# A change to a kernel

A Trainium2 kernel in raw Bass. Each change is traced through the code before it is run; then its result is given, and at the end why.

## The inputs

From the reference program:

~~~python
D_MODEL = 1024
BATCH = 1
SEQ = 256
DEPTH = 1
N_HEADS = 8
HEAD_DIM = 64
ATTN_WIDTH = N_HEADS * HEAD_DIM
ROPE_THETA = 10000.0
MOBA_BLOCK = 256
MOBA_TOPK = 3
Q_CHUNK = 64
SSM_GROUP_SIZE = 16
SSM_GROUPS = 32
SSM_WIDTH = SSM_GROUPS * SSM_GROUP_SIZE
SSM_STATE = 64
DT_MIN = 0.001
DT_MAX = 0.1
IN_WIDTH = SSM_WIDTH + 3 * ATTN_WIDTH + 2 * D_MODEL
N_EXPERTS = 32
TOP_K = 4
D_FF = D_MODEL
SWIGLU_ALPHA = 1.702
SWIGLU_LIMIT = 7.0
MOE_BLOCK = 128
NORM_EPS = 1e-6
NEG_INF = -1e30
DEPTH_2 = 2
NEG_INF_2 = -1e30
TINY = 1e-30
D_FF_2 = 2816
Q_BLOCK = 128
MLA_HEADS = 8
MLA_NOPE = 64
MLA_ROPE = 32
MLA_V = 64
MLA_Q_LORA = 256
MLA_KV_LORA = 128
GLA_HEADS = 4
GLA_DK = 64
GLA_DV = 128
GLA_GATE_RANK = 16
GLA_GATE_TAU = 16.0
GLA_CHUNK = 64
NSA_HEADS = 16
NSA_KV_GROUPS = 4
NSA_HEAD_DIM = 64
NSA_CMP_LEN = 32
NSA_CMP_STRIDE = 16
NSA_CMP_HIDDEN = 128
NSA_SEL_LEN = 64
NSA_TOP_N = 16
NSA_WINDOW = 512
NSA_Q_BLOCK = 64
NSA_FORCE_SCORE = 1e4
HY_IN = sum(HY_SPLITS)
def setup_inputs(seed=0):
    out = dict(first_inputs(seed))
    for name, value in second_inputs(seed + 1).items():
        if name != "x":
            out[name + "_2"] = value
    return out
def setup_inputs(seed=0):
    import zlib
    import numpy as np
    out = dict(_drawn_inputs(seed))
    spreads = {}
    factors = {'ffn_post_g': 3.179,
     'ssm_lam_re': 200.0,
     'b_gate': 8.0,
     'b_up': 8.0,
     'b_down': 8.0,
     'ffn_norm_2': 3.745,
     'mix_norm_2': 3.271,
     'mla_q_norm_2': 8.0,
     'mla_kv_norm_2': 8.0,
     'gla_b_a_2': 3.35,
     'gla_out_norm_2': 7.688,
     'nsa_pos_k_2': 21.42,
     'final_norm_2': 22.846,
     'nsa_pos_v_2': 23.142,
     'ssm_c_re': 4.657}
    for name, (base, spread) in spreads.items():
        noise = np.random.default_rng([zlib.crc32(name.encode()), seed]).standard_normal(out[name].shape)
        drawn = base * np.exp(spread * noise) if base else spread * noise
        out[name] = jnp.asarray(drawn.astype(out[name].dtype))
    for name, factor in factors.items():
        out[name] = (out[name] * factor).astype(out[name].dtype)
    return out
~~~

## The kernel

This version passes the check below. Parts that the changes do not touch are left out, as marked.

~~~python
from contextlib import ExitStack
import numpy as np
import concourse.bass as bass
from concourse import mybir
F32 = mybir.dt.float32
F32R = mybir.dt.float32r
BF16 = mybir.dt.bfloat16
I32 = mybir.dt.int32
ALU = mybir.AluOpType
ACT = mybir.ActivationFunctionType
AX_X = mybir.AxisListType.X
P = 128
S = 256
# ... lines 14 to 18 left out
TINY = 1e-30
E = 32
# ... lines 21 to 44 left out
FFN_POS = {m: p for p, m in enumerate(FFN_DOWNS)}
# ... lines 46 to 89 left out
PARAM_AT, PARAM_W = offsets(PARAMS)
CONST_AT, CONST_W = offsets(CONSTS)
ANGLE_AT, ANGLE_W = offsets([(n, w) for n, _, _, w in ANGLES])
# ... lines 93 to 96 left out
SIGNALS = """small_loaded step_dve step_act step_pool
# ... lines 98 to 101 left out
 heads_T heads_T_act heads_T_dve score_ready negmax exp_done p_norm pT_ready pT_copied o_ready o_copied
# ... lines 103 to 114 left out
ROUTER_PE = {n: i + 1 for i, n in enumerate(["folded 0", "folded 1", "router_ready", "places_ready 1", "places_ready 2", "order_sum", "weights_T", "sorted_sum"])}
ROUTER_DVE = {n: i + 1 for i, n in enumerate(["folded_read 0", "folded_read 1", "chosen", "router_in", "keys_ready", "order_ready", "weights_ready", "flag_ready", "weights_T_done", "sorted_done"])}
class Steps:
    def __init__(self, engine, sem):
        self.engine, self.sem, self.n = engine, sem, 0
    def mark(self, instruction):
        instruction.then_inc(self.sem, 1)
        self.n += 1
        return instruction
    def wait(self, at=None):
        self.engine.wait_ge(self.sem, self.n if at is None else at)
# ... lines 126 to 131 left out
        self.src, self.lo, self.width, self.slot, self.at, self.free, self.sem, self.landed = src, lo, width, slot, at, free, sem, landed
class Batch:
    def __init__(self, q, k, v, out, low=None, first=True, last=True, gate=None, cmp=None):
        self.q, self.k, self.v, self.out, self.low, self.first, self.last, self.gate, self.cmp = q, k, v, out, low, first, last, gate, cmp
        self.n = self.pair = self.first_n = self.first_pair = None
def plan_ring(sig):
# ... lines 138 to 188 left out
    before = list(order)
# ... lines 190 to 230 left out
    for at, j in enumerate(NSA_ORDER):
# ... lines 232 to 238 left out
def par(k, name, a=None, b=None):
    lo, hi = PARAM_AT[name]
    return k["params"][:, lo + (a or 0):(lo + b if b is not None else hi)]
def con(k, name, a=None, b=None):
    lo, hi = CONST_AT[name]
    return k["consts"][:, lo + (a or 0):(lo + b if b is not None else hi)]
def spread(ap, n):
    return ap.unsqueeze(1).to_broadcast([ap.shape[0], n, ap.shape[1]])
def spread_last(ap, n):
    return ap.unsqueeze(2).to_broadcast([ap.shape[0], ap.shape[1], n])
# ... lines 249 to 252 left out
def cond_vector(k, dve):
# ... lines 254 to 256 left out
    k["vs"].mark(dve.tensor_tensor(k["cond"][:, KT:2 * KT], k["cond"][:, 0:KT], k["cond"][:, 2 * KT:3 * KT], ALU.mult))
    k["vs"].mark(dve.memset(k["one_row"][:, :], 1.0))
    k["vs"].mark(dve.memset(k["quarter"][:, :], float(np.float32(TURN * 0.25))))
    for i, value in enumerate((ROUND, -ROUND)):
# ... lines 261 to 265 left out
def ada_tensor(k, pe, j):
# ... lines 267 to 269 left out
    bank = k["ps"][(4, 0, 1)[g]]
    pe.wait_ge(k["landed"][it.slot], it.landed)
    for kk, kt in enumerate(ADA_PARTS[part]):
        for c in range(4):
            at = kk * ADA_GROUP + c * 512
            mm = pe.matmul(bank[32 * c:32 * c + 32, :], k["cond"][:, KT + kt:KT + kt + 1].to_broadcast([P, 32]), k["ring"][it.slot][:, at:at + 512], start=kt == 0, stop=kt == KT - 1)
    mm.then_inc(s["ada_ready"], 1)
def ada_step_tensor(k, pe, i):
# ... lines 278 to 280 left out
    bank = k["ps"][g]
    pe.wait_ge(it.sem, it.landed)
    for c in range(4):
        at = it.at + c * 512
        mm = pe.matmul(bank[32 * c:32 * c + 32, :], k["cond"][:, KT + kt:KT + kt + 1].to_broadcast([P, 32]), k["ring"][it.slot][:, at:at + 512], start=kt == 0, stop=kt == KT - 1)
    mm.then_inc(s["ada_ready"], 1)
def ada_vector(k, dve, g):
    s, vs = k["sig"], k["vs"]
# ... lines 289 to 294 left out
    r, bank = k["ada_r"][:, g, :], k["ps"][(4, 0, 1)[g]]
# ... lines 296 to 300 left out
    if plus:
        lo, hi = plus
        vs.mark(dve.scalar_tensor_tensor(out=r[lo:hi, :], in0=r[lo:hi, :], scalar=1.0, in1=gain[lo:hi, :], op0=ALU.add, op1=ALU.mult))
    if times:
        lo, hi = times
        vs.mark(dve.tensor_tensor(r[lo:hi, :], r[lo:hi, :], gain[lo:hi, :], ALU.mult))
# ... lines 307 to 324 left out
def ada_wide_tensor(k, pe, i):
# ... lines 326 to 330 left out
    sel = con(k, "ident")[:, 32 * c:32 * c + 1].to_broadcast([P, P])
# ... lines 332 to 338 left out
def angles_vector(k, dve):
    s = k["sig"]
    vs = k["vs"]
# ... lines 342 to 344 left out
    for name, col, freq, w in ANGLES:
        lo, hi = ANGLE_AT[name]
        vs.mark(dve.tensor_scalar(ang[:, lo:hi], con(k, freq), k["posf"][:, col:col + 1], None, ALU.mult))
# ... lines 348 to 357 left out
        vs.mark(dve.scalar_tensor_tensor(out=ang, in0=turns, scalar=-part, in1=ang, op0=ALU.mult, op1=ALU.add))
# ... lines 359 to 389 left out
def token_scale_vector(k, dve, i):
# ... lines 391 to 394 left out
    dve.reciprocal(k["ss"][:, 4:6], k["ss"][:, 2:4]).then_inc(s["xn_ready"], 2)
# ... lines 396 to 436 left out
def norm_rows_vector(k, dve, i):
    s = k["sig"]
    vs = k["vs"]
# ... lines 440 to 442 left out
    vs.mark(dve.reciprocal(k["ss"][:, 4:6], k["ss"][:, 2:4]))
# ... lines 444 to 471 left out
        bank = k["ps"][banks[u % len(banks)]][:, 0:d.shape[1]]
# ... lines 473 to 481 left out
def rows_read_scalar(k, act, dsts, j):
    s = k["sig"]
    for t, done in enumerate((s["proj_act"], s["proj_dve"])):
# ... lines 485 to 550 left out
def rope_rotate(eng, steps, dst, src, nh, half, cos, sin, tmp):
# ... lines 552 to 554 left out
    lo, hi = src[:, :, 0:half], src[:, :, half:2 * half]
    steps.mark(eng.tensor_tensor(a, lo, cb, ALU.mult))
    steps.mark(eng.tensor_tensor(b, hi, sb, ALU.mult))
    steps.mark(eng.tensor_tensor(c, hi, cb, ALU.mult))
# ... lines 559 to 563 left out
def angle(k, table, name, p=P):
    lo, hi = ANGLE_AT[name]
    return table[0:p, lo:hi]
def ssm_prep_vector(k, dve):
    s, vs, w = k["sig"], k["vs"], k["ssm_small"]
# ... lines 569 to 591 left out
def ssm_mix_vector(k, dve):
    s, vs, w = k["sig"], k["vs"], k["ssm_small"]
# ... lines 594 to 608 left out
    vs.mark(dve.reciprocal(t3, t2))
# ... lines 610 to 630 left out
    vs = k["vs"]
# ... lines 632 to 659 left out
    s, vs = k["sig"], k["vs"]
# ... lines 661 to 666 left out
        vs.mark(dve.scalar_tensor_tensor(out=a[:, jj, :], in0=time, scalar=ssm_state(k, 6, q * SSM_Q + jj), in1=b[:, jj, :], op0=ALU.mult, op1=ALU.subtract))
    vs.wait()
    for jj in range(SSM_Q):
        vs.mark(dve.scalar_tensor_tensor(out=a[:, jj, :], in0=time, scalar=ssm_state(k, 7, q * SSM_Q + jj), in1=a[:, jj, :], op0=ALU.mult, op1=ALU.add))
# ... lines 671 to 698 left out
    s, vs = k["sig"], k["vs"]
# ... lines 700 to 709 left out
    s, vs = k["sig"], k["vs"]
# ... lines 711 to 719 left out
def ssm_vector(k, dve, tiles):
    s, vs = k["sig"], k["vs"]
    n = SSM_TILES
    C = k["ssm_c"]
    for j in tiles:
        q, jj = divmod(j, SSM_Q)
        A = k["ssm_a"][j % 2]
        decay = k["ssm_small"][:, 3 * n + j:3 * n + j + 1].to_broadcast([P, S])
# ... lines 728 to 751 left out
    lo = PARAM_AT["d_skip"][0]
    dve.scalar_tensor_tensor(out=k["ysT"][:, q, :], in0=k["uT"][:, q, :], scalar=k["params"][:, lo + q:lo + q + 1],
                             in1=k["ps"][6 + q % 2][:, 0:S], op0=ALU.mult, op1=ALU.add).then_inc(s["gelu_in"], 1)
def ssm_tensor(k, pe):
# ... lines 756 to 770 left out
    def outputs(q):
# ... lines 772 to 777 left out
        for n_, (c, trig, part) in enumerate(((0, 0, 0), (1, 1, 1), (2, 0, 1), (2, 1, 0))):
# ... lines 779 to 791 left out
        lo = it.at + (kt % 4) * 512
# ... lines 793 to 839 left out
    k["vs"].mark(dve.tensor_tensor(y, y, k["ssm_sig"][:, b, :], ALU.mult))
    k["vs"].wait()
def rows_turn_tensor(k, pe, jobs):
    s = k["sig"]
    pe.wait_ge(s["rows_dve"], 2)
    pe.wait_ge(s["wide_read"], 2)
    pe.wait_ge(s["ada_rows"], 3)
    for j, pieces in enumerate(jobs):
        if j == 2:
            pe.wait_ge(s["glu_sig"], 2)
        for src, n, col in pieces:
            p = src.shape[0]
            mm = pe.transpose(k["ps"][j][0:n, col:col + p], src, con(k, "ident")[0:p, 0:p])
        mm.then_inc(s["heads_T"], 1)
def turn_read(k, eng, jobs, base, parity):
    s = k["sig"]
    for j, (dst, n, cols, *gain) in enumerate(jobs):
        b = base + j
        if b % 2 != parity:
            continue
        eng.wait_ge(s["heads_T"], b + 1)
        src = k["ps"][b % 4][0:n, 0:cols]
        if parity == 0:
            eng.activation(dst, src, ACT.Copy, scale=gain[0] if gain else 1.0).then_inc(s["heads_T_act"], 1)
        elif gain:
            eng.tensor_scalar(dst, src, gain[0], None, ALU.mult).then_inc(s["heads_T_dve"], 1)
        else:
            eng.tensor_copy(dst, src).then_inc(s["heads_T_dve"], 1)
def turn_one(k, pe, pieces, bank):
    for src, n, col in pieces:
        p = src.shape[0]
        mm = pe.transpose(k["ps"][bank][0:n, col:col + p], src, con(k, "ident")[0:p, 0:p])
    mm.then_inc(k["sig"]["heads_T"], 1)
def turned_copy(k, eng, scalar, job, bank, ready):
    s = k["sig"]
    dst, n, cols, *gain = job
    src = k["ps"][bank][0:n, 0:cols]
    eng.wait_ge(s["heads_T"], ready)
    if scalar:
        eng.activation(dst, src, ACT.Copy, scale=gain[0] if gain else 1.0).then_inc(s["heads_T_act"], 1)
    elif gain:
        eng.tensor_scalar(dst, src, gain[0], None, ALU.mult).then_inc(s["heads_T_dve"], 1)
    else:
        eng.tensor_copy(dst, src).then_inc(s["heads_T_dve"], 1)
def turned(k, eng, total):
    eng.wait_ge(k["sig"]["heads_T_act"], total // 2)
    eng.wait_ge(k["sig"]["heads_T_dve"], total // 2)
def attend_batches(batches, first_batch, first_pair, first_banks):
    pair = first_pair
    for n, u in enumerate(batches):
        u.n, u.pair, u.banks = first_batch + n, pair, 2 * ((first_banks + n) % 3)
        u.first_n, u.first_pair = first_batch, first_pair
        pair += u.last
    return batches
def low_at(pair):
    return pair - HEADS // 2
def out_bank(k, u, single):
    return k["ps"][6] if single else k["ps"][6 + u.pair % 2]
def attend_tensor(k, pe, batches, out_free=None, between=None, after=None, fill=None, single=False):
    s = k["sig"]
    fill = fill or {}
    mask, ident = k["mask_b"][:, 0, :], k["mask_b"][:, 1, :]
    def masks(u, banks):
        ends = [[banks[side][:, lo + keys - P:lo + keys] for side in range(2)] for lo, keys in ((0, P), (P, S))]
        if u.q(0, 0).shape[0] == HD:
            for end in ends:
                for half in range(2):
                    for side in range(2):
                        rows = slice(HD * side, HD * (side + 1))
                        mm = pe.matmul(end[side][:, HD * half:HD * (half + 1)], k["mask_h"][rows, half, :], ident[rows, rows], start=False, stop=True, skip_group_check=True)
        else:
            for end in ends:
                for side in range(2):
                    mm = pe.matmul(end[side], ident, mask, start=False, stop=True, skip_group_check=True)
        return mm
    def score(u):
        if u.n - u.first_n >= 3:
            pe.wait_ge(s["pT_copied"], u.n - 2)
        banks = [k["ps"][u.banks + side] for side in range(2)]
        for lo, keys, t in ((0, P, 0), (P, S, 1)):
            for side in range(2):
# ... lines 921 to 926 stand in the diff
                for b in blocks:
                    mm = pe.transpose(k["ps"][u.banks + side][:, b * P:(b + 1) * P], k["prob"][:, u.n % 2, side, b * P:(b + 1) * P], con(k, "ident"))
        mm.then_inc(s["pT_ready"], 1)
    def weigh(u):
        pe.wait_ge(s["pT_copied"], u.n + 1)
        if single and u.pair - u.first_pair >= 1:
            pe.wait_ge(s["o_copied"], u.pair)
        elif u.first and u.pair - u.first_pair >= 2:
            pe.wait_ge(s["o_copied"], u.pair - 1)
            if u.low is not None:
                pe.wait_ge(s["o_low"], low_at(u.pair) - 2 + 1)
        elif u.first and out_free is not None:
            pe.wait_ge(*out_free)
        o = out_bank(k, u, single)
        end = u.last and u.cmp is None
        for side in range(2):
            pe.matmul(o[HD * side:HD * (side + 1), 0:S], u.v(side, 0), k["probT"][:, u.n % 2, side, 0:S], start=u.first, stop=False)
        for side in range(2):
            mm = pe.matmul(o[HD * side:HD * (side + 1), P:S], u.v(side, 1), k["probT"][:, u.n % 2, side, S:S + P], start=False, stop=end)
        if u.cmp is not None:
            mm = pe.matmul(o[:, 0:S], u.cmp[0], u.cmp[1], start=False, stop=True)
        if u.last:
            mm.then_inc(s["o_ready"], 1)
    score(batches[0])
    if between is not None:
        between()
    score(batches[1])
    for n, u in enumerate(batches):
        if n + 2 < len(batches):
            if ("score", n + 2) in fill:
                fill["score", n + 2]()
            score(batches[n + 2])
        if ("turn", n) in fill:
            fill["turn", n]()
        turn(u)
        if n >= 1:
            weigh(batches[n - 1])
        if after is not None and n in after:
            after[n]()
    if "weigh" in fill:
        fill["weigh"]()
    weigh(batches[-1])
def attend_vector(k, dve, batches, ending=None, fill=None, between=None):
    s, vs = k["sig"], k["vs"]
    def maxima(u):
        st = k["att"][:, u.n % 3, :, :, :]
        banks = k["banks"][:, u.banks:u.banks + 2, :]
# ... lines 974 to 993 stand in the diff
        low_part(dve, u.low, k["ps"][6 + u.pair % 2][:, 0:S], u.out).then_inc(s["o_low"], 1)
    maxima(batches[0])
    if between is not None:
        between()
    maxima(batches[1])
    for n, u in enumerate(batches):
        normalise(u)
        if fill is not None and n in fill:
            fill[n]()
        if n + 2 < len(batches):
            maxima(batches[n + 2])
        if n >= 2 and batches[n - 2].last and u.low is not None:
            low(batches[n - 2])
    if batches[-1].low is not None:
        if ending is not None:
            ending()
        for u in batches[-2:]:
            if u.last:
                low(u)
def attend_scalar(k, act, batches, ending=None, single=False):
    s = k["sig"]
    def exps(u):
        st = k["att"][:, u.n % 3, :, :, :]
# ... lines 1017 to 1027 stand in the diff
    def out(u):
        act.wait_ge(s["o_ready"], u.pair + 1)
        act.activation(u.out, out_bank(k, u, single)[:, 0:S], ACT.Copy).then_inc(s["o_copied"], 1)
    exps(batches[0])
    for n, u in enumerate(batches):
        if n + 1 < len(batches):
            exps(batches[n + 1])
        elif ending is not None:
            ending()
        turned_copy(u)
        if n >= 1 and batches[n - 1].last:
            out(batches[n - 1])
    out(batches[-1])
def moba_batches(k):
    out = []
    for h in range(0, HEADS, 2):
        out.append(Batch(
            q=lambda side, t, h=h: k["qT"][HD * side:HD * (side + 1), h // 2, t * P:(t + 1) * P],
            k=lambda side, n, h=h: k["kT"][HD * side:HD * (side + 1), h // 2, 0:n],
            v=lambda side, t, h=h: k["v"][:, t, (h + side) * HD:(h + side + 1) * HD],
            out=k["yaT"][:, h // 2, :]))
    return attend_batches(out, 0, 0, 0)
def mla_batches(k):
    out = []
    for h in range(0, MLA_H, 2):
        out.append(Batch(
            q=lambda side, t, h=h: k["mqT"][0:MLA_QK, h + side, t * P:(t + 1) * P],
            k=lambda side, n, h=h: k["mkT"][h // 2][0:MLA_QK, side * S:side * S + n],
            v=lambda side, t, h=h: k["mkv"][:, t, (h + side) * P + MLA_NOPE:(h + side + 1) * P],
            out=k["cat_hi"][:, h // 2, :], low=k["cat_lo"][:, h // 2, :]))
    return attend_batches(out, 4, 4, 2)
def nsa_batches(k):
    out = []
    for h in range(0, NSA_H, 2):
        g, at = h // (NSA_H // NSA_G), 3 * h
        for br, (kT, v) in enumerate(((k["ksT"], k["nkv"]), (k["kwT"], k["nwv"]))):
            quad = 32 * (h // 2 % 4)
            out.append(Batch(
                q=lambda side, t, h=h: k["nqT"][HD * side:HD * (side + 1), h // 2, t * P:(t + 1) * P],
                k=lambda side, n, g=g, kT=kT: kT[HD * side:HD * (side + 1), g, 0:n],
                v=lambda side, t, g=g, v=v: v[:, t, NSA_G * HD + g * HD:NSA_G * HD + (g + 1) * HD],
                out=k["cat_hi"][:, h // 2, :], low=k["cat_lo"][:, h // 2, :], first=br == 0, last=br == 1,
                gate=lambda side, t, at=at, br=br: k["gates"][:, t, at + 3 * side + 1 + br:at + 3 * side + 2 + br],
                cmp=(k["vcmp"][quad:quad + 32, h // 8, :], k["cpT"][quad:quad + 32, h // 8, :]) if br == 1 else None))
    return attend_batches(out, 8, 8, 2)
MERGE_SPLITS = ["hT", 0, 1, "ys", 2, 3, "ya", *range(4, 12), *(f"out{i}" for i in range(4))]
MERGE_AT = {name: i + 1 for i, name in enumerate(MERGE_SPLITS)}
def merge_item(p):
    return f"merge{p // 3}" if isinstance(p, int) else f"w_out{int(p[3:]) // 2}"
def merge_columns(p):
    return 2048 * (p % 3) if isinstance(p, int) else 2048 * (int(p[3:]) % 2)
def merge_plain(k, p):
    lo = merge_columns(p)
    return k["ring"][k["plan"][merge_item(p)].slot][:, lo:lo + 2048]
def merge_low(k, p):
    slot, lo = k["plan"][merge_item(p)].slot, merge_columns(p)
    return k["rests"][slot][:, lo:lo + 2048] if lo < 4096 else k["ends"][slot][:, :]
def merge_high(k, p):
    if isinstance(p, int):
        return k["merge_rooms"][p % 4]
    return (k["merge_rooms"][1], k["ends"][1][:, :], k["ends"][2][:, :], k["merge_rooms"][0])[int(p[3:])]
def merge_split_high(k, act, p):
    s = k["sig"]
    if p in range(3):
        it = k["plan"][f"merge0_{p}"]
        act.wait_ge(it.sem, it.landed)
    else:
        it = k["plan"][merge_item(p)]
        act.wait_ge(k["landed"][it.slot], it.landed)
    if isinstance(p, int) and p >= 4:
        act.wait_ge(s["merge_ready"], p - 3)
    elif p in ("out0", "out3"):
        act.wait_ge(s["merge_ready"], 10)
    act.activation(merge_high(k, p), merge_plain(k, p), ACT.Copy).then_inc(s["in_w_hi"], 1)
def merge_split_low(k, dve, p):
    s = k["sig"]
    dve.wait_ge(s["in_w_hi"], MERGE_AT[p])
    low_part(dve, merge_low(k, p), merge_plain(k, p), merge_high(k, p)).then_inc(s["in_w_lo"], 1)
def rows_split_high(k, act, name, rows):
    act.activation(k[name + "_hi"][:, :, :], rows, ACT.Copy).then_inc(k["sig"]["in_w_hi"], 1)
# ... lines 1108 to 1122 left out
def merge_part_tensor(k, pe, p):
# ... lines 1124 to 1135 left out
    hi, lo = merge_high(k, p), merge_low(k, p)
    for kk in range(4):
        kt = 4 * (r % 2) + kk if r < 2 else kk
        w = [part[:, kk * 512:(kk + 1) * 512] for part in (hi, lo)]
        for t in range(TT):
# ... lines 1141 to 1144 left out
            h = [k[f"{rows}_{part}"][:, kt, t * P:(t + 1) * P] for part in ("hi", "lo")]
# ... lines 1146 to 1200 left out
    s, vs = k["sig"], k["vs"]
# ... lines 1202 to 1213 left out
def mix_out_tensor(k, pe, half, t, c):
# ... lines 1215 to 1222 left out
    hi, lo = merge_high(k, f"out{2 * half + c}"), merge_low(k, f"out{2 * half + c}")
    for kk in range(4):
        w = [part[:, kk * 512:(kk + 1) * 512] for part in (hi, lo)]
# ... lines 1226 to 1362 left out
def post_norm_vector(k, dve, src, done, base, row):
    s, vs = k["sig"], k["vs"]
# ... lines 1365 to 1377 left out
    vs.mark(dve.reciprocal(k["ss"][:, 4:6], k["ss"][:, 2:4]))
# ... lines 1379 to 1390 left out
def moe_norm_vector(k, dve):
    s, vs = k["sig"], k["vs"]
# ... lines 1393 to 1407 left out
    vs.mark(dve.reciprocal(k["ss"][:, 4:6], k["ss"][:, 2:4]))
# ... lines 1409 to 1448 left out
def moe_plan():
    units, events, plan = [], [], []
    for a in range(MOE_SWEEPS):
        new, done = len(units), len(events)
        for p, kind in enumerate(MOE_KINDS):
            spans = MOE_SPANS[kind]
            group = [Unit(len(units) + j, p, at, width) for j, (at, width) in enumerate(spans[a] if a < len(spans) else ())]
# ... lines 1456 to 1473 left out
def moe_stream():
    out, last = [], {}
    for a, plan in enumerate(MOE_PLAN):
# ... lines 1477 to 1491 left out
MOE_PLACE = {piece: n for n, piece in enumerate(MOE_STREAM)}
MOE_TAIL = [n for n, piece in enumerate(MOE_STREAM) if piece[0] == 0][-2:]
assert [MOE_STREAM[n] for n in MOE_TAIL] == [(0, E - 1, 4), (0, E - 1, 5)] and MOE_KINDS[-1] == "L"
MOE_FRONT = range(3, 8)
MOE_ENDS = [piece for n, piece in enumerate(MOE_STREAM) if piece[0] == 0][-MOE_RING:]
# ... lines 1497 to 1524 left out
    lo = PARAM_AT["router_w"][0]
    act.wait_ge(s["gcol_done"], 2)
    for kt in range(KT):
        ins = act.activation(k["wr"][:, kt * E:(kt + 1) * E], k["params"][:, lo + kt * E:lo + (kt + 1) * E], ACT.Copy, scale=router_gain(k, kt))
    ins.then_inc(s["gcol_done"], 1)
def router_const_tensor(k, pe):
    s = k["sig"]
    lo = PARAM_AT["router_w"][0]
    for kt in range(KT):
        mm = pe.matmul(k["ps"][3][:, 0:E], router_shift(k, kt).to_broadcast([P, P]), k["params"][:, lo + kt * E:lo + (kt + 1) * E], start=kt == 0, stop=kt == KT - 1)
# ... lines 1535 to 1547 left out
def router_stats_vector(k, dve):
    s, vs = k["sig"], k["vs"]
# ... lines 1550 to 1562 left out
    vs.mark(dve.reciprocal(k["ss"][:, 4:6], k["ss"][:, 2:4]))
# ... lines 1564 to 1568 left out
        ins = dve.tensor_scalar(k["ones"][:, t, 0:MOE_SLOTS], con(k, "time", u.at, u.at + MOE_SLOTS), k["place"][:, t, FIRST_EXPERT:FIRST_EXPERT + 1],
                                k["ss"][:, 4 + t:5 + t], ALU.is_equal, ALU.mult)
# ... lines 1571 to 1595 left out
    bank = k["ps"][6]
# ... lines 1597 to 1602 left out
    bank = k["ps"][5]
# ... lines 1604 to 1609 left out
def sort_tensor(k, pe):
    s = k["sig"]
    pe.wait_ge(s["router_dve"], ROUTER_DVE["weights_ready"])
    for kind, rows in enumerate((k["place"], k["wtok"])):
# ... lines 1614 to 1630 left out
def router_vector(k, dve):
    s, vs = k["sig"], k["vs"]
# ... lines 1633 to 1637 left out
        vs.mark(dve.scalar_tensor_tensor(out=lg[:, t, :], in0=k["ps"][6][:, t * E:(t + 1) * E], scalar=k["ss"][:, 4 + t:5 + t], in1=k["router_c"][:, :], op0=ALU.mult, op1=ALU.add))
    vs.wait()
    for t in range(TT):
        vs.mark(dve.max(out=k["top8"][:, t, :], in_=lg[:, t, :]))
    vs.wait()
    fourth = k["top8"][:, :, TOP_K - 1:TOP_K].to_broadcast([P, TT, E])
# ... lines 1644 to 1650 left out
    vs.mark(dve.tensor_tensor(cum, cum, k["stat"][:, 1, 0:2].unsqueeze(2).to_broadcast([P, TT, E]), ALU.add))
    vs.wait()
    vs.mark(dve.scalar_tensor_tensor(out=k["level"][:, :, :], in0=cum, scalar=TOP_K + 0.5, in1=k["level"][:, :, :], op0=ALU.is_lt, op1=ALU.mult))
# ... lines 1654 to 1658 left out
    vs.mark(dve.scalar_tensor_tensor(out=k["keys"][0:w, :], in0=k["ps"][6][0:w, 2 * E:3 * E], scalar=float(E), in1=con(k, "tie_row")[0:w, :], op0=ALU.mult, op1=ALU.add))
    vs.mark(dve.scalar_tensor_tensor(out=k["counts"][0:w, 1:2], in0=k["ps"][7][0:w, 0:1], scalar=float(E), in1=con(k, "tie_col")[0:w, :], op0=ALU.mult, op1=ALU.add))
# ... lines 1661 to 1670 left out
        vs.mark(dve.scalar_tensor_tensor(out=k["place"][:, t, :], in0=k["ps"][5][:, t * E:(t + 1) * E], scalar=1.0, in1=k["chosen"][:, t, :], op0=ALU.add, op1=ALU.mult))
# ... lines 1672 to 1683 left out
    vs.mark(dve.reciprocal(k["stat"][:, 0, 6:8], k["stat"][:, 0, 4:6]))
    vs.wait()
    for t in range(TT):
        ins = dve.tensor_scalar(k["wtok"][:, t, :], k["wtok"][:, t, :], k["stat"][:, 0, 6 + t:7 + t], None, ALU.mult)
# ... lines 1688 to 1698 left out
def bias_split_vector(k, dve):
    s, vs = k["sig"], k["vs"]
    lo, hi = slice(E, 2 * E), slice(2 * E, 3 * E)
# ... lines 1702 to 1707 left out
    vs.mark(dve.tensor_copy(parts[hi, :], r[hi, :]))
    vs.mark(dve.tensor_copy(parts[lo, :], r[lo, :]))
    vs.wait()
    vs.mark(dve.tensor_tensor(r[hi, :], r[hi, :], parts[hi, :], ALU.subtract))
    vs.wait()
    dve.tensor_copy(parts[hi, :], r[hi, :]).then_inc(s["moe_bias"], 1)
# ... lines 1714 to 1732 left out
def low_part(dve, lo, x, hi):
    return dve.tensor_tensor(lo, x, hi.bitcast(F32), ALU.subtract)
# ... lines 1735 to 1787 left out
def gather_tensor(k, pe, g):
    s = k["sig"]
    lo, hi = gather_columns(g)
# ... lines 1791 to 1793 left out
    for kt in range(KT):
        for t in range(TT):
            at = kt % 4 * P
            mm = pe.matmul(k["ps"][4 + kt // 4][:, at + lo:at + hi], k["x"][:, t, kt * P:(kt + 1) * P], k["ones"][:, t, lo:hi], start=t == 0, stop=t == TT - 1)
        if kt % 4 == 3:
            mm.then_inc(s["moe_xe"], 1)
def moe_tensor(k, pe, sweep, part="whole"):
    s = k["sig"]
    plan = MOE_PLAN[sweep]
    def gate_up(e, between):
        v, u = e.v, e.unit
        q, n = u.n // 2, u.width
        bank = k["ps"][v % 2]
# ... lines 1807 to 1812 left out
        for kh in range(2):
            w = {j // 2: moe_piece(k, pe, sweep, u.p, j) for j in e.gate_parts[kh]}
            for kk in range(4):
                kt = 4 * kh + kk
                for c, (i, h) in enumerate(tiles):
# ... lines 1818 to 1825 left out
        for c, (i, h) in enumerate(tiles):
            at = (2 * i + h) * 512
            mm = pe.matmul(bank[n * c:n * (c + 1), :], k["perm_b"][0:3 * E, u.p:u.p + 1].to_broadcast([3 * E, n]), k["b_parts"][0:3 * E, at:at + 512], start=False, stop=True)
# ... lines 1829 to 1835 left out
    def down(e):
# ... lines 1837 to 1843 left out
        bank = k["ps"][2 + u.n % 2]
        for f in range(4):
# ... lines 1846 to 1851 left out
            for c, piece in enumerate(w):
# ... lines 1853 to 1930 left out
        ins = dve.tensor_tensor(total, total, k["ps"][base + half][:, :], ALU.add)
# ... lines 1932 to 1941 left out
def moe_vector(k, dve, sweep, part="whole"):
    s, ms = k["sig"], k["ms"]
    plan = MOE_PLAN[sweep]
    def slots(at, n, times):
        return con(k, "time", at, at + n).unsqueeze(1).to_broadcast([P, times, n])
# ... lines 1947 to 1964 left out
        bank = k["ps"][v % 2]
# ... lines 1966 to 1972 left out
        ms.mark(dve.scalar_tensor_tensor(out=k["moe_up"][:, :], in0=k["moe_up"][:, :], scalar=1.0, in1=k["moe_gate"][:, :], op0=ALU.add, op1=ALU.mult))
# ... lines 1974 to 2005 left out
def moe_scalar(k, act, sweep, part="whole", ends=False):
# ... lines 2007 to 2009 left out
    def gathered(g):
        q = max(g - 1, 0)
        lo, hi = gather_columns(g)
        if q >= 2:
            act.wait_ge(s["moe_gu"], units[2 * (q - 1)].first)
        for kt in range(KT):
# ... lines 2016 to 2018 left out
            ins = act.activation(k["xeT"][:, q % 2, kt, lo:hi], k["ps"][4 + kt // 4][:, at + lo:at + hi], ACT.Identity, scale=router_gain(k, kt), bias=router_shift(k, kt))
# ... lines 2020 to 2067 left out
def moe_sync(k, sp, sweep):
    s = k["sig"]
    e = {}
    for n in range(len(MOE_AHEAD), len(MOE_STREAM)):
# ... lines 2072 to 2086 left out
        if n == MOE_TAIL[0]:
# ... lines 2088 to 2090 left out
            for lo in (0, half):
                for c, m in enumerate(MOE_TAIL):
# ... lines 2093 to 2099 left out
FIRST_BANK = {3: 0, 6: 0, **{i: 2 * (FFN_STEPS * q % 2) for q, i in enumerate(FFN_NORM)}}
FFN_LAST = FFN_STEPS - 1
def ffn_turns():
# ... lines 2103 to 2106 left out
    def pair(m):
        for n, room in enumerate((3, 0, 1, 3, 0, 1, 0 if m + 2 == FFN_STEPS else 3)):
# ... lines 2109 to 2143 left out
def room_free(s, q, what):
    at = [n for n, (_, each) in enumerate(FFN_TURNS) if each == what][0]
    room = FFN_TURNS[at][0]
    before = [each for r, each in FFN_TURNS[:at] if r == room]
# ... lines 2148 to 2150 left out
        q, before = q - 1, [each for r, each in FFN_TURNS if r == room]
# ... lines 2152 to 2188 left out
    lo = 2 * (FFN_PARITY[m] ^ q % 2)
# ... lines 2190 to 2196 left out
def step_rows(k, q, m):
    if m in FFN_PAIRS:
        return [pair_banks(k, q, m)[0], k["behind"][:, 2560:3072]]
    if m - 1 in FFN_PAIRS:
        return [k["gate"], k["joined"][:, :]]
# ... lines 2202 to 2211 left out
def sum_room(k, name):
    return {"S1": k["gate"], "S3": k["behind"][:, 2560:3072], "S2": k["joined"][:, :], "S4": k["behind"][:, 2048:2560]}[name]
def ffn_tensor(k, pe, q, nxt=None):
# ... lines 2215 to 2290 left out
        rows, bank = gated_rows(k, m), turn_back_bank(k, q, m)
# ... lines 2292 to 2295 left out
    def down(m):
# ... lines 2297 to 2307 left out
        if last:
            for u, (t, half) in enumerate(quarters(q < 3)):
# ... lines 2310 to 2354 left out
def ffn_vector(k, dve, q, gain):
    s, vs = k["sig"], k["vs"]
# ... lines 2357 to 2386 left out
    def sums_low():
        for n, name in enumerate(FFN_SUMS):
# ... lines 2389 to 2412 left out
    def join(m, name):
        a, b, c, d = pair_banks(k, q, m)
        first, fifth = k["behind"][:, 2048:2560], k["behind"][:, 2560:3072]
        keep = k["gate"]
# ... lines 2417 to 2536 left out
def ffn_scalar(k, act, q, gain, following=None):
# ... lines 2538 to 2556 left out
    def sums_high():
        for n, name in enumerate(FFN_SUMS):
# ... lines 2559 to 2561 left out
        form, bank = (("A11 B11", 0), ("S4 B22", 2))[n]
# ... lines 2563 to 2636 left out
def final_vector(k, dve):
    s, vs = k["sig"], k["vs"]
# ... lines 2639 to 2649 left out
    def finish(t):
        dve.wait_ge(s["root"], 8 + t + 1)
        vs.mark(dve.reciprocal(k["ss"][:, 4 + t:5 + t], k["ss"][:, 2 + t:3 + t]))
# ... lines 2653 to 2693 left out
def lora_squares_scalar(k, act, t):
    s = k["sig"]
    act.wait_ge(*((s["proj_act"], HY_BASE // 2 + 1) if t == 0 else (s["proj_dve"], HY_BASE // 2 + 1)))
    for c, (lo, w) in enumerate(((0, Q_LORA), (Q_LORA, KV_LORA))):
# ... lines 2698 to 2703 left out
def lora_norm_vector(k, dve):
    s, vs = k["sig"], k["vs"]
# ... lines 2706 to 2709 left out
    vs.mark(dve.reciprocal(k["small"][:, 8:12], k["small"][:, 4:8]))
    vs.wait()
    for t in range(TT):
        for c, (lo, w) in enumerate(((0, Q_LORA), (Q_LORA, KV_LORA))):
# ... lines 2714 to 2737 left out
        bank = lora_bank(k, u)
# ... lines 2739 to 2756 left out
def mla_rows(k, eng, steps, t, done, tmp):
# ... lines 2758 to 2764 left out
    kr1 = kr.unsqueeze(1)
# ... lines 2766 to 2797 left out
        lo = 64 * hh
# ... lines 2799 to 2821 left out
        lo = 64 * hh
# ... lines 2823 to 2835 left out
def gla_gate_vector(k, dve, between):
    s, vs = k["sig"], k["vs"]
# ... lines 2838 to 2857 left out
    for c in range(2):
        b = k["gb"][:, c, :].rearrange("p (n i) -> p n i", n=NCH)
        last = b[:, :, CHUNK - 1:CHUNK].to_broadcast([P, NCH, CHUNK])
# ... lines 2861 to 2877 left out
    s, vs = k["sig"], k["vs"]
# ... lines 2879 to 2889 left out
def gla_norm_vector(k, dve):
    s, vs = k["sig"], k["vs"]
# ... lines 2892 to 2894 left out
    vs.mark(dve.reciprocal(k["small"][:, 24:32], k["small"][:, 16:24]))
# ... lines 2896 to 2908 left out
    s, vs = k["sig"], k["vs"]
# ... lines 2910 to 2971 left out
def gla_turned_vector(k, dve):
    s = k["sig"]
    for b in range(2):
        dve.wait_ge(s["heads_T_act"], HY_HALF + 7 + b + 1)
        hi, lo = gla_turn_jobs(k)[1][b]
        low_part(dve, lo, k["ps"][b][:, :], hi).then_inc(s["heads_T_dve"], 1)
# ... lines 2978 to 3025 left out
def gate_part(k, name):
# ... lines 3027 to 3029 left out
    at = 1024 if name == "hi" else 1536
    return k["ends"][slot][:, at:at + KT * 3 * NSA_H]
def gates_high(k, act):
# ... lines 3033 to 3035 left out
    act.activation(gate_part(k, "hi"), gate_part(k, "plain"), ACT.Copy).then_inc(s["gate_sig"], 1)
def gates_low(k, dve):
    s = k["sig"]
    dve.wait_ge(s["gate_sig"], 1)
    low_part(dve, gate_part(k, "lo"), gate_part(k, "plain"), gate_part(k, "hi")).then_inc(s["gate_in"], 1)
def gates_tensor(k, pe):
# ... lines 3042 to 3045 left out
    for kt in range(KT):
        w = [gate_part(k, part)[:, kt * n:(kt + 1) * n] for part in ("hi", "lo")]
# ... lines 3048 to 3103 left out
    vs = k["vs"]
# ... lines 3105 to 3129 left out
def cmp_heads_vector(k, dve):
    s, vs = k["sig"], k["vs"]
# ... lines 3132 to 3134 left out
    for side in range(2):
        vs.mark(dve.tensor_scalar(k["vcmp"][:, :, side * HD:(side + 1) * HD], k["ps"][7][:, 0:2 * HD].rearrange("p (a b) -> p a b", a=2), con(k, "pair_rows", side, side + 1), None, ALU.mult))
# ... lines 3137 to 3142 left out
    s, vs = k["sig"], k["vs"]
# ... lines 3144 to 3149 left out
def cmp_weights_vector(k, dve):
    s, vs = k["sig"], k["vs"]
# ... lines 3152 to 3169 left out
    vs.mark(dve.tensor_scalar(k["cs"][:, :, :], k["cs"][:, :, :], TINY, None, ALU.max))
    vs.wait()
    vs.mark(dve.reciprocal(k["cs"][:, :, :], k["cs"][:, :, :]))
# ... lines 3173 to 3190 left out
        ins = act.activation(k["gates"][:, t, :], k["ps"][7][:, 48 * t:48 * (t + 1)], ACT.Sigmoid, scale=k["ss"][:, 4 + t:5 + t])
# ... lines 3192 to 3202 left out
def program(nc, src, out):
    ctx = ExitStack()
    with ctx:
# ... lines 3206 to 3259 left out
        k["gate"], k["sg"], k["up"] = work[:, 1024:1536], work[:, 1536:2048], work[:, 2048:2560]
# ... lines 3261 to 3329 left out
        place(a, "prob", [P, 2, 2, 3 * P])
# ... lines 3331 to 3402 left out
        place2(a, second, "prob", [P, 2, 2, 3 * P])
# ... lines 3404 to 3435 left out
        for name, shape in (("prob", [P, 2, 2, 3 * P]), ("probT", [P, 2, 2, 3 * P])):
# ... lines 3437 to 3442 left out
        lo = PARAM_AT["ffn_g"][0]
        for q in range(4):
            gain["ffn", q] = k["params"][:, lo + q * KT:lo + (q + 1) * KT]
        lo = PARAM_AT["mix_g"][0]
# ... lines 3447 to 3625 left out
                each["vs"] = Steps(dve, s["step_dve"]) if each is k else k["vs"]
# ... lines 3627 to 3641 left out
            k["vs"].mark(dve.tensor_copy(k["mask_b"][:, 0, :], con(k, "causal")))
            k["vs"].mark(dve.tensor_copy(k["mask_b"][:, 1, :], con(k, "ident")))
            k["vs"].mark(dve.tensor_copy(k["mask_h"][:, :, :].rearrange("p a b -> p (a b)"), con(k, "causal_keys")))
# ... lines 3645 to 3927 left out
def expert_pieces(gate, up, down_):
    n = gate.shape[0]
    both = np.stack([w.reshape(n, 2, 4, P, MOE_STEPS, 2, 256) for w in (gate, up)], axis=6)
# ... lines 3931 to 3933 left out
def ffn_pieces(gate, up, down_):
    n = gate.shape[1] // STEP_COLS
    both = np.stack([w.reshape(KT, P, n, STEP_COLS) for w in (gate, up)], axis=3)
# ... lines 3937 to 3970 left out
def layout(a):
# ... lines 3972 to 4009 left out
    for g in range(3):
        cols = slice(g * ADA_GROUP, (g + 1) * ADA_GROUP)
        by_kt = by_tile(w["ada_w"][:, cols])
        for part, kts in enumerate(ADA_PARTS):
# ... lines 4014 to 4020 left out
    arr["merge"] = np.stack([flat(cols(gate, c), cols(branch, c)) for c in range(2) for gate, branch in ((gs, w["w_ssm_branch"]), (ga, w["w_attn_branch"]))])
# ... lines 4022 to 4031 left out
    for j, it in enumerate(items):
# ... lines 4033 to 4045 left out
def kernel(**inputs):
# ... lines 4047 to 4050 left out
    src = {n: nc.dram_tensor(f"in_{n}", v.shape, mybir.dt.from_np(v.dtype), kind="ExternalInput").ap() for n, v in arrays.items()}
# ... lines 4052 to 4055 left out
~~~

## The check

Each version is built for the chip and then run in the instruction-level simulator with its race detector on. The run must end, and the outputs must be finite and agree with the reference within bounds. A version can fail by a data race, a semaphore race, a deadlock, NaN or inf, wrong values, a read of memory that it has not written, or a refusal by the build. The simulator fills memory that was never written with NaN and refuses most reads of bytes that still belong to an earlier tile.

## Change 1, to the kernel above

~~~diff
--- before.py
+++ after.py
@@ -921,6 +921,7 @@
                 pe.matmul(banks[side][:, lo:lo + keys], u.q(side, t), u.k(side, keys), start=t == 0, stop=False, skip_group_check=True)
         masks(u, banks).then_inc(s["score_ready"], 1)
     def turn(u):
+        pe.wait_ge(s["exp_done"], 2 * u.n + 2)
         for t, blocks in enumerate(((0,), (1, 2))):
             pe.wait_ge(s["p_norm"], 2 * u.n + t + 1)
             for side in range(2):
@@ -974,20 +975,26 @@
         dve.wait_ge(s["score_ready"], u.n + 1)
         dve.tensor_reduce(st[:, 1, 0, :], banks[:, :, 0:P], AX_X, ALU.max, negate=True)
         dve.tensor_reduce(st[:, 1, 1, :], banks[:, :, P:3 * P], AX_X, ALU.max, negate=True).then_inc(s["negmax"], 1)
+    def inverse(sums, out):
+        vs.mark(dve.tensor_scalar(sums, sums, TINY, None, ALU.max))
+        vs.wait()
+        vs.mark(dve.reciprocal(out, sums))
+        vs.wait()
     def normalise(u):
         st = k["att"][:, u.n % 3, :, :, :]
-        dve.wait_ge(s["exp_done"], u.n + 1)
-        vs.mark(dve.tensor_scalar(st[:, 2, :, :], st[:, 2, :, :], TINY, None, ALU.max))
-        vs.wait()
-        vs.mark(dve.reciprocal(st[:, 3, :, :], st[:, 2, :, :]))
-        vs.wait()
+        if u.gate is not None:
+            dve.wait_ge(s["exp_done"], 2 * u.n + 2)
+            inverse(st[:, 2, :, :], st[:, 3, :, :])
         for t, (lo, hi) in enumerate(((0, P), (P, 3 * P))):
-            for side in range(2):
-                p = k["prob"][:, u.n % 2, side, lo:hi]
-                if u.gate is not None:
+            if u.gate is None:
+                dve.wait_ge(s["exp_done"], 2 * u.n + t + 1)
+                inverse(st[:, 2, t, :], st[:, 3, t, :])
+                p = k["prob"][:, u.n % 2, :, lo:hi]
+                ins = dve.tensor_tensor(p, p, st[:, 3, t, :].unsqueeze(2).to_broadcast([P, 2, hi - lo]), ALU.mult)
+            else:
+                for side in range(2):
+                    p = k["prob"][:, u.n % 2, side, lo:hi]
                     ins = dve.tensor_scalar(p, p, st[:, 3, t, side:side + 1], u.gate(side, t), ALU.mult, ALU.mult)
-                else:
-                    ins = dve.tensor_scalar(p, p, st[:, 3, t, side:side + 1], None, ALU.mult)
             ins.then_inc(s["p_norm"], 1)
     def low(u):
         dve.wait_ge(s["o_copied"], u.pair + 1)
@@ -1017,11 +1024,11 @@
         act.wait_ge(s["negmax"], u.n + 1)
         if u.n - u.first_n >= 2:
             act.wait_ge(s["pT_ready"], u.n - 1)
-        for side in range(2):
-            for t, (lo, hi) in enumerate(((0, P), (P, 3 * P))):
+        for t, (lo, hi) in enumerate(((0, P), (P, 3 * P))):
+            for side in range(2):
                 ins = act.activation(k["prob"][:, u.n % 2, side, lo:hi], k["ps"][u.banks + side][:, lo:hi], ACT.Exp, bias=st[:, 1, t, side:side + 1],
                                      accum_out=st[:, 2, t, side:side + 1])
-        ins.then_inc(s["exp_done"], 1)
+            ins.then_inc(s["exp_done"], 1)
     def turned_copy(u):
         act.wait_ge(s["pT_ready"], u.n + 1)
         act.activation(k["probT"][:, u.n % 2, :, :], k["banks"][:, u.banks:u.banks + 2, 0:3 * P], ACT.Copy).then_inc(s["pT_copied"], 1)
~~~

### Trace

1. The hunks, in order.
- Hunk 1, `turn` on TensorE: adds `pe.wait_ge(s["exp_done"], 2 * u.n + 2)` ahead of the transposes into `k["ps"][u.banks + side]`.
- Hunk 2, `attend_vector`: adds `inverse`. `normalise` now waits per `t` on `exp_done` for ungated batches, and once at `2 * u.n + 2` for gated ones. The ungated scaling becomes one `tensor_tensor` over both sides of `prob`. Touches `att` rows 2 and 3, `prob`, `step_dve`, `p_norm`.
- Hunk 3, `exps` on ScalarE: loops swapped to `t` outer, `side` inner. `exp_done` rises twice per batch instead of once.

2. Count of `exp_done`. Each batch increments after (t=0, side 1) and after (t=1, side 1). Numbering is continuous: MoBA n = 0..3, MLA n = 4..7, NSA 8 head pairs × 2 branches, n = 8..23. After batch n the value is 2n+2.
- n=0: VectorE waits 1, then 2; TensorE waits 2.
- n=5: VectorE waits 11, 12; TensorE 12.
- n=8 (gated): both wait 18.
- n=23: both wait 48, the final total.
All increments come from ScalarE in the printed code, on the activation itself, and the Trainium skill's page "PSUM — Partial Sum Buffer" gives the ScalarE queue as strict FIFO. Every value thus belongs to one instruction. The old scheme also put the increment on the last activation to cover the earlier ones. The largest value, 48, equals what `p_norm` already reaches (2·23+2).

3. Does any other place wait on `exp_done` with an old count? The printed lines name it only in `SIGNALS`, `turn`, `normalise` and `exps`. The bodies of `fill`, `between`, `ending` and `program` are left out, so they cannot be checked; the statement is that the parts left out are untouched by the change.

4. Does value 2n+1 cover what the first half of `normalise` reads? It reads `st[:, 2, 0, :]`, both sides, and `prob[:, n % 2, :, 0:128]`. With `t` outer, the first two activations are (t=0, side 0) and (t=0, side 1), writing `prob[.., side, 0:128]` and `accum_out=st[:, 2, 0, side]`; the increment rides on the second. Both are covered. Under the old loop order they would not have been, and hunk 3 swaps that order. For t=1 the wait 2n+2 covers columns 128:384 and `st[:, 2, 1, :]`.

5. New overlap: VectorE works on t=0 while ScalarE runs t=1 of the same batch. Do bytes coincide?
- VectorE writes `st[:, 2, 0, 0:2]`, `st[:, 3, 0, 0:2]`, and `prob` columns 0:128 of side 0 and side 1 (flat 0:128 and 384:512 in the slot).
- ScalarE writes `st[:, 2, 1, side]` and `prob` columns 128:384 of each side (flat 128:384 and 512:768); it reads `st[:, 1, 1, side]` and PSUM.
The element sets are disjoint, though the strided pattern of VectorE encloses 128:384 in its span. No PSUM is touched by `normalise`, so no bank pair arises here.

6. Would TensorE now write a score bank while ScalarE still reads it? `turn` at t=0 waits `p_norm` ≥ 2n+1, which for an ungated batch now follows only `exp_done` 2n+1. The transposes write `k["ps"][u.banks + side][:, 0:128]`, while the t=1 exps read columns 128:384 of those same banks. The same PSUM page states that a TensorE write and a ScalarE read in one bank and quadrant collide even at different columns. Hunk 1 closes this: `pe.wait_ge(s["exp_done"], 2 * u.n + 2)` stands before the first transpose, so for n=0 all four exps on banks 0 and 1 are complete, and for n=4 (banks 4, 5, wait 10) likewise. The `maxima` reads of those banks precede through `negmax` → exps → `exp_done`.

7. Same-engine chains on VectorE. `inverse` marks the `max`, calls `vs.wait()`, marks the `reciprocal`, waits again; the following multiply reads `st[:, 3, ..]` after that wait. Neighbours: the t=0 multiply (writes `prob` 0:128, reads `st[:, 3, 0, :]`) is followed by the t=1 `max` on `st[:, 2, 1, :]` and the reciprocal into `st[:, 3, 1, :]`: other bytes. `vs` counts dynamically through `self.n`, so four marks per ungated batch instead of two keep their waits right. An absolute `wait(at)` elsewhere is not among the printed lines. The total of `step_dve` grows by 2 × 8 = 16.

8. Reuse of `att` slot n % 3. Exps of n+3 write `st[:, 2]` and wait `negmax` ≥ n+4 and `pT_ready` ≥ n+2. `pT_ready` n+2 comes from `turn(n+1)`, which waits `p_norm` 2n+4 from `normalise(n+1)`, later than every access of `normalise(n)`. The reciprocal of n+3 into `st[:, 3]` follows the multiply of n with several `vs.wait()` between, and also through the chain `p_norm` → `pT_ready` → `exp_done` 2(n+3)+1.

9. Reuse of `prob` slot n % 2. Exps of n+2 wait `pT_ready` ≥ n+1, raised by the last transpose of `turn(n)`, which waited `p_norm` 2n+2. The wait stands at the head of `exps`, before the swapped loops, so it guards all four writes. `p_norm` still rises once per `t`, on the last scaling instruction, in both branches.

10. Can the added wait deadlock? Before the change `turn(n)` waited on `p_norm` 2n+1, which needed all four exps of n. The new TensorE wait asks for exactly that event. VectorE now waits for the same event or an earlier one. No dependency is added that the passing version lacked, so no cycle is new.

11. Legality of the new operands. `p = k["prob"][:, u.n % 2, :, lo:hi]` is [128, 2, 128] or [128, 2, 256]. `st[:, 3, t, :]` is [128, 2]; `unsqueeze(2).to_broadcast([P, 2, hi - lo])` gives the matching shape with a zero step innermost, the form of `spread_last`. Both inputs lie in SBUF and start at partition 0, so they meet the same-quadrant rule on the Trainium skill's page "VectorE: DVE Perf Modes". The output aliases the first input exactly, element for element. Partitions come from dim 0 only. The dtype of `prob` is set in lines left out; the product is the same value the old `tensor_scalar` wrote there. No allocation changes.

12. Values. Ungated: each side and `t` is multiplied by `st[:, 3, t, side]`, the reciprocal of max(sum, 1e-30), as before. The last index of `st` is the side and matches dim 1 of `p`. Gated batches run the old instructions after a wait for all four exps. Every sum read is written by its `accum_out` first.

13. Weighing. No fault follows from the printed lines. The riskiest new access is the t=0 transpose into a score bank during the t=1 exps, closed by `pe.wait_ge(s["exp_done"], 2 * u.n + 2)`. Next is the interleaved but disjoint use of `prob` and `att` in step 5. What remains open is an unseen use of `exp_done` with an old count. The version should pass.

Verdict before the run: it passes the check (chance of passing: 88 in 100).

### Result

The version passed the check. It also gave the right result on a Trainium2 chip.

## Why change 1 passed

A near version failed with a data race:

~~~text
PsumBankConflict: PSUM bank conflict (core 0): PE WRITE(bank) and the earlier Activation READ(bank) both use PSUM bank 0, partitions 0-31, and nothing orders them: the earlier instruction is Activation instruction #72 and engine PE is only synchronized with Activation instructions through #71.
Prior Instruction I-7972 : ACT Activation out=[dt.float32@prob_set+128:[[1536, 128], [1, 256]], dt.float32@att_set+10:[[48, 128], [1, 1]]] in=[dt.float32@bank_set+128:[[4096, 128], [1, 256]], dt.float32@att_set+6:[[48, 128], [1, 1]], 1, 0] func=ActivationFunctionType.Exp 
[cut]
~~~

From that version to this one:

~~~diff
--- before.py
+++ after.py
@@ -922,4 +922,5 @@
         masks(u, banks).then_inc(s["score_ready"], 1)
     def turn(u):
+        pe.wait_ge(s["exp_done"], 2 * u.n + 2)
         for t, blocks in enumerate(((0,), (1, 2))):
             pe.wait_ge(s["p_norm"], 2 * u.n + t + 1)
~~~

The change lets the t=0 scaling of an ungated batch start after two of the four exps: `dve.wait_ge(s["exp_done"], 2 * u.n + t + 1)`. So `p_norm` at 2n+1 no longer implies that ScalarE has left the score banks. In the passing kernel it did, because the single `exp_done` increment followed all four exps.

The added `pe.wait_ge(s["exp_done"], 2 * u.n + 2)` at the head of `turn` restores that order. Without it, the near version met a PE write in bank 0 unordered against I-7972, an Exp reading 256 columns from offset 128. That is the t=1, side 0 activation of a batch on banks 0 and 1, likely n=0. PE was synchronized only through Activation #71, one short of #72, which fits the t=0 increment. The write is not named; it is likely the t=0 transpose into columns 0:128.

The columns are disjoint, yet the rule is by bank and quadrant. The message states it, and the Trainium skill's page "PSUM — Partial Sum Buffer" agrees: a TensorE write and a ScalarE read collide even at different columns, with an error status and mostly wrong data for the reader. The near version on a chip: not run.

The loop swap in `exps` makes value 2n+1 cover both sides at t=0. This version also gave the right result on a chip.

The trace in hindsight. The bank check decided it: step 6 named the t=0 transpose into a score bank during the t=1 exps and closed it with `pe.wait_ge(s["exp_done"], 2 * u.n + 2)`, the line whose absence failed the near version. Steps 8 and 9 state the `pT_ready` wait of `exps` without its condition `if u.n - u.first_n >= 2`: the first two batches of a group (n = 4, 5 and n = 8, 9) do not wait on it in `exps`, so for them the order after the earlier group comes from `turned_copy`, which waits on `pT_ready` in every batch of that group. Steps 3, 7 and 11 rested on left-out lines: another wait on `exp_done` with an old count, an absolute `wait(at)`, and the dtype of `prob`. The pass settles that none of these breaks the run, and the message prints `prob` as float32. The pass also settles step 5: the interleaved, disjoint accesses to `prob` and `att` drew no race report."}

To carry over. When a completion signal is split so that a consumer starts on part of a batch, list every later wait that relied on the old signal to mean "all reads done". For PSUM, check that a TensorE write still waits for the last ScalarE read of that bank and quadrant, whatever the columns.
